# A change to a kernel

A Trainium2 kernel in Tile. Each change is traced through the code before it is run; then its result is given, and at the end why.

## The inputs

From the reference program:

~~~python
D_MODEL = 1024
BATCH = 1
SEQ = 256
DEPTH = 2
CHUNK = 64
N_META = 16
CONV_WIDTH = 31
POOL_WINDOWS = (2, 4, 8, 16)
N_POOL_GROUPS = len(POOL_WINDOWS)
POOL_GROUP = D_MODEL // N_POOL_GROUPS
D_FF = 2816
N_EXPERTS = 8
TOP_K = 2
D_FF_EXPERT = 3584
N_MIX_A = (DEPTH + 1) // 2
N_MIX_B = DEPTH // 2
N_DENSE = (DEPTH + 1) // 2
N_MOE = DEPTH // 2
RMS_EPS = 1e-6
LN_EPS = 1e-5
DEPTH_2 = 1
HEAD_DIM = 64
NSA_HEADS = 8
NSA_KV_GROUPS = 2
NSA_HPG = NSA_HEADS // NSA_KV_GROUPS
NSA_WIDTH = NSA_HEADS * HEAD_DIM
NSA_KV_WIDTH = NSA_KV_GROUPS * HEAD_DIM
CMP_LEN = 32
CMP_STRIDE = 16
CMP_HIDDEN = 2 * HEAD_DIM
SLC_BLOCK = 64
SLC_TOPN = 16
WINDOW = 512
MOBA_HEADS = 8
MOBA_WIDTH = MOBA_HEADS * HEAD_DIM
MOBA_BLOCK = 256
MOBA_TOPK = 3
TOTAL_HEADS = NSA_HEADS + MOBA_HEADS
Q_CHUNK = 32
COL_WIDTHS = (NSA_WIDTH, 6 * NSA_KV_WIDTH, 3 * NSA_HEADS, NSA_WIDTH, 3 * MOBA_WIDTH, MOBA_WIDTH, 2 * D_MODEL)
DEPTH_3 = 1
LRU_W = 256
LRU_BLOCKS = 4
LRU_BLOCK_W = LRU_W // LRU_BLOCKS
def setup_inputs(seed=0):
    out = dict(first_inputs(seed))
    for name, value in second_inputs(seed + 1).items():
        if name != "x":
            out[name + "_2"] = value
    for name, value in third_inputs(seed + 2).items():
        if name != "x":
            out[name + "_3"] = value
    return out
def setup_inputs(seed=0):
    import zlib
    import numpy as np
    out = dict(_drawn_inputs(seed))
    spreads = {}
    factors = {'cmp_pe_k_2': 8.0,
     'norm_mix_g_3': 5.151,
     'lru_ba_3': 26.22,
     'lru_bx_3': 8.0,
     'mlstm_ig_b_3': 64.0,
     'norm_ffn_g_3': 5.549,
     'final_norm_g_3': 7.673}
    for name, (base, spread) in spreads.items():
        noise = np.random.default_rng([zlib.crc32(name.encode()), seed]).standard_normal(out[name].shape)
        drawn = base * np.exp(spread * noise) if base else spread * noise
        out[name] = __import__('jax').numpy.asarray(drawn.astype(out[name].dtype))
    for name, factor in factors.items():
        out[name] = (out[name] * factor).astype(out[name].dtype)
    return out
~~~

## The kernel

This version passes the check below. Parts that the changes do not touch are left out, as marked.

~~~python
from contextlib import ExitStack
import concourse.bass as bass
import concourse.tile as tile
from concourse import mybir
F32 = mybir.dt.float32
F32R = mybir.dt.float32r
I32 = mybir.dt.int32
AF = mybir.ActivationFunctionType
OP = mybir.AluOpType
AX = mybir.AxisListType
PSUM = bass.MemoryType.PSUM
P = 128
D = 1024
KC = D // P
SEQ = 256
NMETA = 16
T0 = SEQ + NMETA
TAPS = 31
FF = 2816
NE = 8
FE = 3584
HD = 64
BIG = 1e30
def f(x):
    return x.bitcast(F32)
class Kit:
    def __init__(self, ctx, tc):
        self.tc, self.nc = tc, tc.nc
        self.rows, self.pre, self.pieces = {}, {}, 2
        self.const = ctx.enter_context(tc.tile_pool(name="const", bufs=1, reuse_waits="tile"))
        self.rawp = ctx.enter_context(tc.tile_pool(name="rawp", bufs=8))
        self.hip = ctx.enter_context(tc.tile_pool(name="hip", bufs=3))
        self.lop = ctx.enter_context(tc.tile_pool(name="lop", bufs=3))
        self.ps = ctx.enter_context(tc.tile_pool(name="ps", bufs=1, space=PSUM))
        nc = self.nc
        jp = self.const.tile([P, P], F32, name="jp")
        nc.gpsimd.iota(jp, pattern=[[1, P]], base=0, channel_multiplier=-1,
                       allow_small_or_imprecise_dtypes=True)
        self.ident = self.const.tile([P, P], F32, name="ident")
        nc.vector.tensor_scalar(self.ident, jp, 0.0, None, op0=OP.is_equal)
        self.identr = self.const.tile([P, P], F32R, name="identr")
        nc.vector.tensor_copy(self.identr, self.ident)
        self.upper = self.const.tile([P, P], F32, name="upper")
        nc.vector.tensor_scalar(self.upper, jp, 0.0, None, op0=OP.is_gt)
        self.jp = jp
        self.slots = self.const.tile([P, 2 * P], F32, name="slots")
        nc.gpsimd.iota(self.slots, pattern=[[1, 2 * P]], base=0, channel_multiplier=0,
                       allow_small_or_imprecise_dtypes=True)
        self.mean_w = self.const.tile([P, P], F32, name="mean_w")
        nc.vector.memset(self.mean_w, 1.0 / D)
        self.ones = self.const.tile([P, P], F32, name="ones")
        nc.vector.memset(self.ones, 1.0)
        self.eps = self.const.tile([P, 2], F32, name="eps")
        nc.vector.memset(self.eps[:, 0:1], 1e-6)
        nc.vector.memset(self.eps[:, 1:2], 1e-5)
    def mm_tile(self, shape, name="mm"):
        return self.ps.tile(shape, F32, tag="mm", name=name, bufs=4)
    def acc_tile(self, shape, name="acc"):
        return self.ps.tile(shape, F32, tag="acc", name=name, bufs=2)
    def tp_tile(self, shape, dt=F32, name="tp"):
        return self.ps.tile(shape, dt, tag="tp", name=name, bufs=2)
    def stream(self, parts, key=None):
        raw = self.pre.pop(key, None) if key is not None else None
        return self.parts_of(self.load(parts) if raw is None else raw)
    def load(self, parts):
        nc = self.nc
        if not isinstance(parts, (list, tuple)):
            parts = [parts]
        a = parts[0].shape[1]
        n = sum(v.shape[2] for v in parts)
        raw = self.rawp.tile([P, a, n], F32, tag="raw", name="raw")
        at = 0
        for v in parts:
            nc.sync.dma_start(raw[:, :, at:at + v.shape[2]], v)
            at += v.shape[2]
        return raw
    def parts_of(self, raw):
        nc = self.nc
        _, a, n = raw.shape
        hi = self.hip.tile([P, a, n], F32R, tag="whi", name="whi")
        lo = self.lop.tile([P, a, n], F32R, tag="wlo", name="wlo")
        step = -(-a // self.pieces)
        for k in range(0, a, step):
            ks = slice(k, min(k + step, a))
            nc.scalar.copy(hi[:, ks, :], raw[:, ks, :])
            nc.vector.tensor_sub(lo[:, ks, :], raw[:, ks, :], f(hi[:, ks, :]))
        return hi, lo
    def mm3(self, out, lhi, llo, rhi, rlo, start, stop):
        mm = self.nc.tensor.matmul
        mm(out, lhi, rhi, start=start, stop=False)
        mm(out, lhi, rlo, start=False, stop=False)
        mm(out, llo, rhi, start=False, stop=stop)
    def split(self, hi, lo, src):
        self.nc.scalar.copy(hi, src)
        self.nc.vector.tensor_sub(lo, src, f(hi))
    def row_bcast(self, pool, vec, name):
        t = pool.tile([P, D], F32, name=name)
        self.nc.gpsimd.dma_start(t, bass.AP(tensor=vec.tensor, offset=vec.offset,
                                            ap=[[0, P], [1, D]]))
        return t
    def load_vectors(self, name, queue, groups):
        nc = self.nc
        R = sum(ap.shape[0] for _, ap in groups)
        vec = self.const.tile([P, KC, R], F32, name=name)
        at = 0
        with self.tc.tile_pool(name=name + "r", bufs=1, reuse_waits="tile") as pool:
            vr = pool.tile([R, D], F32, name=name + "r")
            if any(ap.shape[1] < D for _, ap in groups):
                nc.vector.memset(vr, 0.0)
            for names, ap in groups:
                for k, n in enumerate(names):
                    self.rows[n] = vec, at + k
                queue.dma_start(vr[at:at + ap.shape[0], 0:ap.shape[1]], ap)
                at += ap.shape[0]
            tp = self.tp_tile([P, KC, 64])
            for c in range(KC):
                nc.tensor.transpose(tp[:, c, 0:R], vr[:, c * P:(c + 1) * P], self.ident[0:R, 0:R])
            nc.vector.tensor_copy(vec, tp[:, :, 0:R])
    def v(self, name, c, k=0):
        vec, r = self.rows[name]
        return vec[:, c, r + k:r + k + 1]
    def add_square(self, pool, ss, x, c, tag="sq", bufs=2):
        sq = pool.tile(list(x.shape), F32, tag=tag, name="sq", bufs=bufs)
        self.nc.scalar.activation(sq, x, AF.Square)
        self.nc.tensor.matmul(ss, self.mean_w, sq, start=c == 0, stop=c == KC - 1)
    def rstd(self, pool, r, ss):
        self.nc.scalar.activation(r, ss, AF.Sqrt, bias=self.eps[:, 0:1])
        self.nc.vector.reciprocal(r, r)
    def warm(self, func, after, square=False):
        junk = self.const.tile([1, 2], F32, name="warm", bufs=2)
        src = after[0:1, 0:1]
        if square:
            self.nc.scalar.activation(junk[:, 0:1], src, AF.Square)
            src = junk[:, 0:1]
        self.nc.scalar.activation(junk[:, 1:2], src, func)
    def gain_split(self, hi, lo, src, gain, c):
        g = self.v(gain, c)
        self.nc.scalar.activation(hi, src, AF.Copy, scale=g)
        self.nc.vector.scalar_tensor_tensor(lo, src, g, f(hi), op0=OP.mult, op1=OP.subtract)
    def row_rstd(self, pool, x, name="rr", tag="junk"):
        nc = self.nc
        ss = pool.tile([P, 2], F32, name=name)
        for i in range(2):
            junk = pool.tile([P, D], F32, tag=tag, name="junk")
            nc.scalar.activation(junk, x[:, i, :], AF.Square, accum_out=ss[:, i:i + 1])
        nc.scalar.activation(ss, ss, AF.Sqrt, bias=self.eps[:, 0:1], scale=1.0 / D)
        nc.vector.reciprocal(ss, ss)
        return ss
    def row_norm_turn(self, pool, hi, lo, x, gain, tmp=None):
        nc = self.nc
        r = self.row_rstd(pool, x)
        xn = pool.tile([P, 2, D], F32, name="xnr")
# ... lines 153 to 161 left out
    def proj_cols(self, w, hi, lo, n, evac, width=P):
        whi, wlo = w
        for j in range(whi.shape[2] // width):
            ps = self.mm_tile([P, n])
            s = slice(j * width, (j + 1) * width)
            for k in range(KC):
                self.mm3(ps[0:width], whi[:, k, s], wlo[:, k, s], hi[:, k, :], lo[:, k, :],
                         k == 0, k == KC - 1)
            evac(j, ps)
    def proj_rows(self, ws, hi, lo, evac):
        n = ws[0][0].shape[2]
        ps = [self.mm_tile([P, n], name=f"pr{i}") for i in range(2)]
        done = 0
        for whi, wlo in ws:
# ... lines 176 to 184 left out
    def turn_split(self, hi, lo, src, n):
        for c in range(n):
            tp = self.tp_tile([P, 2 * P])
            for i in range(2):
                self.nc.tensor.transpose(tp[:, i * P:(i + 1) * P], src[:, i, c * P:(c + 1) * P], self.ident)
            self.split(hi[:, c, :], lo[:, c, :], tp)
    def out_rows(self, w, hi, lo, nk, evac):
        ps = [[(self.mm_tile if i else self.acc_tile)([P, 512], name=f"po{i}{h}") for h in range(2)]
              for i in range(2)]
        for k0 in range(0, nk, 2):
            whi, wlo = self.stream(w[:, k0:k0 + 2, :])
            for k in range(2):
                for i in range(2):
                    ts = slice(i * P, (i + 1) * P)
                    for h in range(2):
                        ns = slice(h * 512, (h + 1) * 512)
                        self.mm3(ps[i][h], hi[:, k0 + k, ts], lo[:, k0 + k, ts], whi[:, k, ns],
                                 wlo[:, k, ns], k0 + k == 0, k0 + k == nk - 1)
        for i in range(2):
            for h in range(2):
                evac(i, slice(h * 512, (h + 1) * 512), ps[i][h])
def view(w):
    return w.rearrange("(k p) n -> p k n", p=P)
def first_dense(K, I, xT, r1):
    tc, nc = K.tc, K.nc
    with ExitStack() as s0:
        main = s0.enter_context(tc.tile_pool(name="l0", bufs=1, reuse_waits="tile"))
        uhi = main.tile([P, KC, T0], F32R, name="uhi")
        ulo = main.tile([P, KC, T0], F32R, name="ulo")
        r = main.tile([P, T0], F32, name="r")
        with ExitStack() as s1:
            inp = s1.enter_context(tc.tile_pool(name="inp", bufs=1, reuse_waits="tile"))
            xr = inp.tile([P, 2, D], F32, name="xr")
            mr = inp.tile([NMETA, D], F32, name="mr")
# ... lines 219 to 238 left out
        with tc.tile_pool(name="conv", bufs=1, reuse_waits="tile") as cv:
            conformer(K, I, cv, uhi, ulo, r)
        r = main.tile([P, T0], F32, name="r2")
        with tc.tile_pool(name="ffn0", bufs=1, reuse_waits="tile") as fp:
            ss = K.tp_tile([P, T0], name="ss2")
            W = view(I["conv_w_pw2"][0])
            vhi = fp.tile([P, KC, T0], F32R, name="vhi")
            vlo = fp.tile([P, KC, T0], F32R, name="vlo")
            for t in range(4):
                w = K.stream(W[:, :, t * 256:(t + 1) * 256])
                def ev(j, ps):
                    c = 2 * t + j
                    nc.vector.scalar_tensor_tensor(xT[:, c, :], ps, K.v("b_pw2", c), xT[:, c, :],
                                                   op0=OP.add, op1=OP.add)
                    K.gain_split(vhi[:, c, :], vlo[:, c, :], xT[:, c, :], "ffn0", c)
                    K.add_square(fp, ss, xT[:, c, :], c)
# ... lines 255 to 257 left out
            NF = FF // P
            own = [fp.tile([P, NF - KC, T0], F32R, name=f"h{n}") for n in ("hi", "lo")]
            hhi, hlo = ([o[:, k, :] for k in range(NF - KC)] + [u[:, k, :] for k in range(KC)]
                        for o, u in zip(own, (uhi, ulo)))
            WG, WU = view(I["ffn_w_gate"][0]), view(I["ffn_w_up"][0])
            gate_up_cols(K, fp, lambda t: WG[:, :, t * 256:(t + 1) * 256],
                         lambda t: WU[:, :, t * 256:(t + 1) * 256], vhi, vlo, r, hhi, hlo, T0)
            WD = view(I["ffn_w_down"][0])
# ... lines 266 to 283 left out
def conformer(K, I, cv, uhi, ulo, r):
    nc = K.nc
    y = cv.tile([P, KC, T0], F32, name="y")
    vec, row = K.rows["taps"]
    taps = vec[:, :, row:row + TAPS]
    t_hi = cv.tile([P, KC, TAPS], F32R, name="t_hi")
    t_lo = cv.tile([P, KC, TAPS], F32, name="t_lo")
    nc.scalar.copy(t_hi, taps)
    nc.vector.tensor_sub(t_lo, taps, f(t_hi))
    part7 = cv.tile([P, P], F32, name="part7")
    nc.vector.memset(part7, 1.0 / (7 * P))
    PC = 7
    def conv_vector(c, up):
        def tap(k):
            if k == 0:
                nc.vector.tensor_scalar(y[:, c, :], up[:, 0:T0], K.v("taps", c), K.v("b_dw", c),
                                        op0=OP.mult, op1=OP.add)
            else:
                nc.vector.scalar_tensor_tensor(y[:, c, :], up[:, k:k + T0], K.v("taps", c, k), y[:, c, :],
                                               op0=OP.mult, op1=OP.add)
        return tap
    def conv_tensor(c, h, l, taps=TAPS):
        pc = K.acc_tile([P, T0])
        for k0 in range(0, taps, PC):
            nk = min(PC, taps - k0)
            dh = cv.tile([P, PC, P], F32R, name="dh", bufs=4)
            dl = cv.tile([P, PC, P], F32R, name="dl", bufs=4)
# ... lines 311 to 319 left out
    W = view(I["conv_w_pw1"][0])
    m0 = cv.tile([P, T0], F32, name="m0")
    ups = []
    for t in range(4):
# ... lines 324 to 326 left out
        def ev_g(j, ps):
            sg = cv.tile([P, T0], F32, name="sg", bufs=2)
            nc.vector.tensor_mul(sg, ps, r)
            nc.scalar.activation(sg, sg, AF.Sigmoid, bias=K.v("b_g", 2 * t + j))
            sig[j] = sg
        def ev_a(j, ps):
            up = cv.tile([P, TAPS - 1 + T0], F32, name="up", bufs=7)
            nc.vector.memset(up[:, 0:TAPS - 1], 0.0)
            nc.vector.tensor_mul(up[:, TAPS - 1:], ps, r)
            nc.vector.scalar_tensor_tensor(up[:, TAPS - 1:], up[:, TAPS - 1:], K.v("b_a", 2 * t + j),
                                           sig[j], op0=OP.add, op1=OP.mult)
            h = l = None
            if t >= 2:
                h = cv.tile([P, TAPS - 1 + T0], F32R, name="uh", bufs=4)
                l = cv.tile([P, TAPS - 1 + T0], F32R, name="ul", bufs=4)
                K.split(h, l, up)
            ups.append((up, h, l))
# ... lines 344 to 356 left out
    ps = K.mm_tile([P, T0])
# ... lines 358 to 370 left out
    dm = cv.tile([P, T0], F32, tag="up", name="dm", bufs=7)
    nc.vector.tensor_copy(dm, dp)
    var = cv.tile([P, T0], F32, tag="up", name="var", bufs=7)
# ... lines 374 to 383 left out
def gate_up_cols(K, pool, wg_of, wu_of, uhi, ulo, r, hhi, hlo, n):
    nc = K.nc
    for t in range(FF // 256):
        wg = K.stream(wg_of(t))
        wu = K.stream(wu_of(t))
        sg = {}
        def ev_g(j, ps):
            s = pool.tile([P, n], F32, name="sgl", bufs=2)
            if r is None:
                nc.scalar.activation(s, ps, AF.Silu)
            else:
                nc.vector.tensor_mul(s, ps, r)
                nc.scalar.activation(s, s, AF.Silu)
            sg[j] = s
        def ev_u(j, ps):
            h = pool.tile([P, n], F32, name="hid", bufs=2)
            nc.vector.tensor_mul(h, ps, sg[j])
            if r is not None:
                nc.vector.tensor_mul(h, h, r)
            K.split(hhi[2 * t + j], hlo[2 * t + j], h)
        K.proj_cols(wg, uhi, ulo, n, ev_g)
        K.proj_cols(wu, uhi, ulo, n, ev_u)
def first_pool(K, I, xT, r):
    tc, nc = K.tc, K.nc
    with ExitStack() as s0:
        pp = s0.enter_context(tc.tile_pool(name="pool", bufs=1, reuse_waits="tile"))
        whi, wlo = K.stream(I["pool_w_group"][0].rearrange("g (k p) n -> p (g k) n", p=P))
        hi = pp.tile([P, KC, SEQ], F32R, name="plhi")
        lo = pp.tile([P, KC, SEQ], F32R, name="pllo")
        xg, cur = {}, {}
        for g in (3, 2, 1, 0):
            xg[g] = pp.tile([P, 2, T0], F32, name="xg", bufs=4)
# ... lines 416 to 418 left out
        for g in (3, 2, 1, 0):
# ... lines 420 to 423 left out
            while step < w:
                nxt = pp.tile([P, 2, T0], F32, name=f"pw{g}", bufs=2)
# ... lines 426 to 428 left out
        for g in (1, 0, 2, 3):
            cs = slice(2 * g, 2 * g + 2)
            d = pp.tile([P, 2, SEQ], F32, name="pd", bufs=2)
# ... lines 432 to 443 left out
class Moe:
    def __init__(self, K, I, pool, h3T, row, wr, g, i8, slots):
        self.K, self.I, self.pool, self.row = K, I, pool, row
        tc, nc = K.tc, K.nc
        self.comb = pool.tile([P, 2, NE], F32, name="comb")
        self.slot = pool.tile([P, 2, NE], F32, name="slot")
        self.rms = pool.tile([P, 2], F32, name="rms")
        self.over = pool.tile([1, 1], I32, name="over")
        self.xhi = pool.tile([P, 2, D], F32R, name="xhi")
        self.xlo = pool.tile([P, 2, D], F32R, name="xlo")
        self.iota = slots
        with ExitStack() as s:
            tmp = s.enter_context(tc.tile_pool(name="route", bufs=1, reuse_waits="tile"))
# ... lines 457 to 462 left out
            sq = tmp.tile([P, 2, 2], F32, name="sq")
            for i in range(2):
                for h in range(2):
# ... lines 466 to 471 left out
                    xr = tmp.tile([P, 512], F32, name="xr", bufs=2)
                    nc.gpsimd.tensor_mul(xr, row[:, i, ns], g[:, ns])
                    K.split(self.xhi[:, i, ns], self.xlo[:, i, ns], xr)
            for i in range(2):
                for h in range(2):
                    junk = tmp.tile([P, 512], F32, name="xr", bufs=2)
# ... lines 478 to 483 left out
    def choose(self, tmp, pl, i8):
        K = self.K
        nc = K.nc
        L = tmp.tile([P, 2, NE], F32, name="L")
        nc.vector.tensor_copy(L, pl)
        m = self.pool.tile([P, 2, 2], F32, name="m")
        ix = tmp.tile([P, 2, 2], F32, name="ix")
        oh = [self.pool.tile([P, 2, NE], F32, name=f"oh{k}") for k in range(2)]
        L2 = tmp.tile([P, 2, NE], F32, name="L2")
        t = tmp.tile([P, 2, NE], F32, name="t")
# ... lines 494 to 505 left out
        M = tmp.tile([P, 2, NE], F32, name="M")
# ... lines 507 to 513 left out
        mx = tmp.tile([P, 1], F32, name="mx")
# ... lines 515 to 520 left out
    def combine(self):
        nc, tmp, m, oh = self.K.nc, self.pool, self.m, self.oh
        e = tmp.tile([P, 2, 3], F32, name="e")
        t = tmp.tile([P, 2, NE], F32, name="tc")
# ... lines 525 to 533 left out
    def pair(self, pool, e0, base):
        K = self.K
        nc = K.nc
        sel = pool.tile([P, 2, 2 * P], F32R, name="sel", bufs=1)
        selT = pool.tile([P, 2, SEQ], F32R, name="selT", bufs=2)
        gh = pool.tile([P, KC, 2 * P], F32R, name="gh", bufs=2)
        gl = pool.tile([P, KC, 2 * P], F32R, name="gl", bufs=2)
# ... lines 541 to 553 left out
        rs = pool.tile([P, 2], F32, name="rs", bufs=2)
# ... lines 555 to 565 left out
    def expert(self, pool, e, j, gathered):
        K, I = self.K, self.I
# ... lines 568 to 571 left out
        WG, WU, WD = (view(I[n][0, e]) for n in ("moe_w_gate", "moe_w_up", "moe_w_down"))
        NB = FE // 512
        py = [K.acc_tile([P, 512], name=f"py{h}") for h in range(2)]
        down = None
        def run_down(d):
            b, hh, hl = d
            for q0 in range(0, 4, 2):
                whi, wlo = K.stream(WD[:, 4 * b + q0:4 * b + q0 + 2, :])
                for q in range(2):
                    k = 4 * b + q0 + q
                    qs = slice((q0 + q) * P, (q0 + q + 1) * P)
                    for h in range(2):
                        ns = slice(h * 512, (h + 1) * 512)
                        K.mm3(py[h], hh[:, qs], hl[:, qs], whi[:, q, ns], wlo[:, q, ns],
                              k == 0, k == 4 * NB - 1)
        for b in range(NB):
# ... lines 588 to 597 left out
            sg = pool.tile([P, 512], F32, name="msg", bufs=2)
# ... lines 599 to 606 left out
            hh = pool.tile([P, 512], F32R, name="mhh", bufs=2)
            hl = pool.tile([P, 512], F32R, name="mhl", bufs=2)
# ... lines 609 to 611 left out
        for h in range(2):
            ns = slice(h * 512, (h + 1) * 512)
            yh = pool.tile([P, 512], F32R, name="yh", bufs=1)
            yl = pool.tile([P, 512], F32R, name="yl", bufs=1)
# ... lines 616 to 623 left out
    def run(self, pool, base):
        nxt = self.pair(pool, 0, base)
        if base == 0:
            self.combine()
        for e in range(NE):
            j = e % 2
            if j == 0:
                cur = nxt
            elif e + 1 < NE:
                nxt = self.pair(pool, e + 1, base)
            self.expert(pool, e, j, cur)
def router_weights(K, I, pool):
    nc = K.nc
    wr = pool.tile([P, KC, NE], F32, name="wr")
    nc.scalar.dma_start(wr, view(I["moe_w_router"][0]))
    for c in range(KC):
        nc.vector.tensor_scalar(wr[:, c, :], wr[:, c, :], K.v("ffn1", c), None, op0=OP.mult)
    i8 = pool.tile([P, 2, NE], F32, name="i8")
    nc.gpsimd.iota(i8, pattern=[[0, 2], [1, NE]], base=0, channel_multiplier=0,
                   allow_small_or_imprecise_dtypes=True)
    return wr, K.row_bcast(pool, I["ffn_norm_g"][1], "gffn"), i8
def first_moe(K, I, h3T, row, router, routed, cap=P):
    tc, nc = K.tc, K.nc
    with ExitStack() as s0:
        pool = s0.enter_context(tc.tile_pool(name="moe", bufs=1, reuse_waits="tile"))
        moe = Moe(K, I, pool, h3T, row, *router, K.slots)
        routed()
        with tc.tile_pool(name="moe_a", bufs=1, reuse_waits="tile") as work:
            moe.run(work, 0)
        most = nc.values_load(moe.over[0:1, 0:1], min_val=0, max_val=SEQ)
        with tc.If(most > cap):
            with tc.tile_pool(name="moe_b", bufs=1, reuse_waits="tile") as work:
                moe.run(work, P)
    K.pieces = 2
def first_norm(K, I, row):
    nc = K.nc
    with K.tc.tile_pool(name="fnorm", bufs=1, reuse_waits="tile") as pool:
        g = K.row_bcast(pool, I["final_norm_g"], "gfin")
        r = K.row_rstd(pool, row)
        for i in range(2):
            nc.vector.scalar_tensor_tensor(row[:, i, :], row[:, i, :], r[:, i:i + 1], g,
                                           op0=OP.mult, op1=OP.mult)
def slopes():
    return [float(2.0 ** (-8.0 * i / 16)) for i in range(1, 17)]
def second_block(K, I, x):
    tc, nc = K.tc, K.nc
    W = view(I["w_in_2"][0])
    sl = slopes()
    with ExitStack() as s0:
        b2 = s0.enter_context(tc.tile_pool(name="b2", bufs=1, reuse_waits="tile"))
        uhi = b2.tile([P, KC, SEQ], F32R, tag="big0", name="uhi")
        ulo = b2.tile([P, KC, SEQ], F32R, tag="big1", name="ulo")
# ... lines 676 to 679 left out
        with tc.tile_pool(name="b2n", bufs=1, reuse_waits="tile") as tmp:
            K.row_norm_turn(tmp, uhi, ulo, x, "pre2")
        qa = b2.tile([P, 4, SEQ], F32, tag="f0", name="qa")
# ... lines 683 to 686 left out
        dm = b2.tile([P, 3 * P], F32, name="dm")
# ... lines 688 to 692 left out
        kT = b2.tile([P, 2, SEQ], F32, name="kT")
        vr = b2.tile([P, 2, 2, P], F32, name="vr")
        vtp = s0.enter_context(tc.tile_pool(name="b2v", bufs=1, reuse_waits="tile"))
        for b in range(2):
            w = K.stream(W[:, :, 768 + 256 * b:1024 + 256 * b])
            def ev(j, ps):
                if j == 0:
                    nc.scalar.copy(kT[:, b, :], ps)
                    return
                vt = vtp.tile([P, SEQ], F32, name="vt", bufs=1)
                nc.scalar.copy(vt, ps)
                tp = K.tp_tile([P, 2, P])
                for i in range(2):
                    nc.tensor.transpose(tp[:, i, :], vt[:, i * P:(i + 1) * P], K.ident)
                nc.vector.tensor_copy(vr[:, b], tp)
            K.proj_cols(w, uhi, ulo, SEQ, ev)
        kcT = b2.tile([P, 2, 15], F32, name="kcT")
        vblk = b2.tile([P, 8, HD], F32, name="vblk")
        with tc.tile_pool(name="b2c", bufs=1, reuse_waits="tile") as tmp:
            compress(K, I, W, tmp, uhi, ulo, kcT, vblk)
        gates = b2.tile([P, 2, 24], F32, name="gates")
        with tc.tile_pool(name="b2g", bufs=1, reuse_waits="tile") as tmp:
            def ev_gate(j, ps):
                gt = tmp.tile([24, SEQ], F32, name="gt")
                nc.scalar.activation(gt, ps[0:24], AF.Sigmoid)
                tp = K.tp_tile([P, 2, 24])
                for i in range(2):
                    nc.tensor.transpose(tp[:, i, :], gt[:, i * P:(i + 1) * P], K.ident[0:24, 0:24])
                nc.vector.tensor_copy(gates, tp)
            K.proj_cols(K.stream(W[:, :, 1280:1304]), uhi, ulo, SEQ, ev_gate, width=24)
        qb = b2.tile([P, 4, SEQ], F32, tag="f1", name="qb")
        kb = b2.tile([P, 4, SEQ], F32, tag="f2", name="kb")
        for t in range(4):
            w = K.stream(W[:, :, 1816 + 256 * t:2072 + 256 * t])
            def ev(j, ps):
                if t < 2:
                    nc.scalar.activation(qb[:, 2 * t + j, :], ps, AF.Copy, scale=HD ** -0.5)
                else:
                    nc.scalar.copy(kb[:, 2 * t - 4 + j, :], ps)
            K.proj_cols(w, uhi, ulo, SEQ, ev)
        vb = b2.tile([P, 2, 512], F32, tag="f3", name="vb")
        rows_of(K, W, 2840, uhi, ulo, lambda i, ps: nc.scalar.copy(vb[:, i, :], ps))
        oa = b2.tile([P, 2, 512], F32, tag="oa", name="oa")
        cmp_attention(K, b2, qa, kcT, vblk, gates, oa, sl)
        wk = s0.enter_context(tc.tile_pool(name="b2w", bufs=1, reuse_waits="tile"))
        ob = wk.tile([P, 2, 512], F32, tag="ob", name="ob")
# ... lines 739 to 747 left out
        z = [wk.tile([P, 2, 512], F32, tag=f"z{b}", name=f"z{b}") for b in range(2)]
        rows_of(K, W, 1304, uhi, ulo, lambda i, ps: nc.scalar.activation(z[0][:, i, :], ps, AF.Silu))
        rows_of(K, W, 3352, uhi, ulo, lambda i, ps: nc.scalar.activation(z[1][:, i, :], ps, AF.Silu))
        sg = wk.tile([P, 16, SEQ], F32, name="sgm")
        for t in range(8):
            w = K.stream(W[:, :, 3864 + 256 * t:4120 + 256 * t])
            K.proj_cols(w, uhi, ulo, SEQ,
                        lambda j, ps: nc.scalar.activation(sg[:, 2 * t + j, :], ps, AF.Sigmoid))
        yh, yl = [], []
        for b, o in enumerate((oa, ob)):
            for i in range(2):
                nc.vector.tensor_mul(o[:, i, :], o[:, i, :], z[b][:, i, :])
            yh.append(b2.tile([P, 4, SEQ], F32R, tag=f"f{2 * b}", name=f"yh{b}"))
            yl.append(b2.tile([P, 4, SEQ], F32R, tag=f"f{2 * b + 1}", name=f"yl{b}"))
            K.turn_split(yh[b], yl[b], o, 4)
        mhi = b2.tile([P, KC, SEQ], F32R, tag="big0", name="mhi")
        mlo = b2.tile([P, KC, SEQ], F32R, tag="big1", name="mlo")
        WB = [view(I["w_branch_a_2"][0]), view(I["w_branch_b_2"][0])]
        for t in range(2):
            w = [K.stream(v[:, :, t * 512:(t + 1) * 512]) for v in WB]
            for j in range(4):
                c = 4 * t + j
                s = slice(j * P, (j + 1) * P)
                ps = []
                for b in range(2):
                    ps.append(K.mm_tile([P, SEQ]))
                    for k in range(4):
                        K.mm3(ps[b], w[b][0][:, k, s], w[b][1][:, k, s], yh[b][:, k, :], yl[b][:, k, :],
                              k == 0, k == 3)
                m = [wk.tile([P, SEQ], F32, tag="s", name=f"m{b}", bufs=2) for b in range(2)]
                for b in range(2):
                    nc.vector.tensor_mul(m[b], ps[b], sg[:, 8 * b + c, :])
                nc.vector.tensor_add(m[0], m[0], m[1])
                K.split(mhi[:, c, :], mlo[:, c, :], m[0])
        r = wk.tile([P, 2, D], F32, tag="sgm", name="r")
        g = K.row_bcast(wk, I["norm_post_2"][0], "z0")
        K.out_rows(view(I["w_o_2"][0]), mhi, mlo, KC, lambda i, ns, ps: nc.scalar.copy(r[:, i, ns], ps))
        rs = K.row_rstd(wk, r, "rso", "z1")
        for i in range(2):
# ... lines 787 to 789 left out
def rows_of(K, W, c0, uhi, ulo, evac, n=512):
    step = 2048 // n
    K.proj_rows([K.stream(W[:, k:k + step, c0:c0 + n]) for k in range(0, KC, step)], uhi, ulo, evac)
def compress(K, I, W, tmp, uhi, ulo, kcT, vblk):
    nc = K.nc
    w1 = tmp.tile([P, 32, P], F32, name="w1")
    pe = tmp.tile([32, P], F32, name="pe")
    w2 = tmp.tile([P, 3, HD], F32, name="w2")
# ... lines 798 to 802 left out
    peT = tmp.tile([P, 32], F32, name="peT")
# ... lines 804 to 806 left out
    kv = tmp.tile([P, 2, SEQ], F32, name="kv")
    side = tmp.tile([P, SEQ], F32, name="side")
    def ev(j, ps):
        own = slice(j * HD, (j + 1) * HD)
        other = slice((1 - j) * HD, (2 - j) * HD)
        nc.scalar.copy(kv[own, j, :], ps[own])
        nc.vector.tensor_copy(side[other], ps[other])
        nc.scalar.dma_start(kv[own, 1 - j, :], side[other])
    K.proj_cols(K.stream(W[:, :, 512:768]), uhi, ulo, SEQ, ev)
    blk = tmp.tile([P, 32, 2, 15], F32, name="blk")
    for g in range(2):
        kg = kv[:, g, :]
        src = bass.AP(tensor=kg.tensor, offset=kg.offset, ap=[list(kg.ap[0]), [1, 32], [16, 15]])
        nc.vector.tensor_tensor(blk[:, :, g, :], src, peT[:, :, None].to_broadcast([P, 32, 15]), op=OP.add)
    ph = [K.mm_tile([P, 30], name=f"ph{b}") for b in range(2)]
    for b in range(2):
        bs = slice(b * HD, (b + 1) * HD)
        for l in range(32):
            nc.tensor.matmul(ph[b], w1[bs, l, :], blk[bs, l], start=l == 0, stop=l == 31)
    hk = tmp.tile([P, 30], F32, name="hk")
    hv = tmp.tile([P, 2, 4, 16], F32, name="hv")
    hs = tmp.tile([P, 2, 15], F32, name="hs")
# ... lines 829 to 837 left out
    own = tmp.tile([P, 8, 16], F32, name="own")
# ... lines 839 to 841 left out
    mine = tmp.tile([P, 8], F32, name="mine")
# ... lines 843 to 845 left out
def cmp_attention(K, b2, qa, kcT, vblk, gates, oa, sl):
    nc = K.nc
    with K.tc.tile_pool(name="cmpa", bufs=1, reuse_waits="tile") as tmp:
        dist = tmp.tile([P, 2, 15], F32, name="dist")
        nc.gpsimd.iota(dist, pattern=[[P, 2], [-16, 15]], base=-31, channel_multiplier=1,
                       allow_small_or_imprecise_dtypes=True)
        seen = tmp.tile([P, 2, 15], F32, name="seen")
        nc.vector.tensor_scalar(seen, dist, 0.0, None, op0=OP.is_ge)
        off = tmp.tile([P, 2, 15], F32, name="off")
        nc.vector.tensor_scalar(off, seen, 1.0, BIG, op0=OP.subtract, op1=OP.mult)
        p = tmp.tile([P, 2, 8, 16], F32, name="pc")
        nc.vector.memset(p, 0.0)
        pg = [K.mm_tile([P, 2, 4, 16], name=f"pg{g}") for g in range(2)]
        for h in range(8):
# ... lines 860 to 863 left out
            b = tmp.tile([P, 2, 15], F32, name="bias", bufs=2)
# ... lines 865 to 867 left out
        m = tmp.tile([P, 16], F32, name="mc")
# ... lines 869 to 878 left out
        for i in range(2):
            tp = K.tp_tile([P, P])
            nc.tensor.transpose(tp, p[:, i].rearrange("p h n -> p (h n)"), K.ident)
            pt = tmp.tile([P, P], F32, name="ptc", bufs=2)
# ... lines 883 to 887 left out
def attention(K, b2, dm, head, sl, o, gate, add):
    nc = K.nc
    po = [K.acc_tile([P, 8, HD], name=f"pa{i}") for i in range(2)]
    rs = b2.tile([P, 2, 8], F32, name="rs", bufs=2)
    for h in range(8):
        q, k, v = head(h)
        ps = K.mm_tile([P, 3 * P])
        nc.tensor.matmul(ps[:, 0:P], q[:, 0:P], k[:, 0:P], start=True, stop=True)
        nc.tensor.matmul(ps[:, P:], q[:, P:], k, start=True, stop=True)
        s = b2.tile([P, 3 * P], F32, name="s", bufs=2)
        nc.vector.scalar_tensor_tensor(s, dm, -sl[h], ps, op0=OP.mult, op1=OP.add)
        m = b2.tile([P, 2], F32, name="am", bufs=3)
# ... lines 900 to 906 left out
        pt = b2.tile([P, 3 * P], F32, name="pt", bufs=2)
# ... lines 908 to 915 left out
    for i in range(2):
        ov = o[:, i, :].rearrange("p (h d) -> p h d", h=8)
        c = rs[:, i, :][:, :, None].to_broadcast([P, 8, HD])
        if add:
            t = b2.tile([P, 8, HD], F32, name="ot", bufs=1)
# ... lines 921 to 924 left out
def third_mix(K, I, x):
    tc, nc = K.tc, K.nc
    W = view(I["w_in_3"][0])
    with ExitStack() as s0:
        b3 = s0.enter_context(tc.tile_pool(name="b3", bufs=1, reuse_waits="tile"))
        uhi = b3.tile([P, KC, SEQ], F32R, tag="big0", name="uhi")
        ulo = b3.tile([P, KC, SEQ], F32R, tag="big1", name="ulo")
        with tc.tile_pool(name="b3n", bufs=1, reuse_waits="tile") as tmp:
            K.row_norm_turn(tmp, uhi, ulo, x, "mix3")
        ys = [[b3.tile([P, 2, SEQ], F32R, name=f"y{n}{b}") for n in "hl"] for b in range(3)]
        def cols(c0, n, evac, width=P):
            K.proj_cols(K.stream(W[:, :, c0:c0 + n]), uhi, ulo, SEQ, evac, width)
        wk = s0.enter_context(tc.tile_pool(name="b3w", bufs=1, reuse_waits="tile"))
        causal = wk.tile([P, 3 * P], F32, name="causal")
        nc.vector.memset(causal, BIG)
        strict = wk.tile([P, 3 * P], F32, name="strict")
# ... lines 941 to 946 left out
        qk = wk.tile([P, 4, SEQ], F32, tag="q0", name="qk")
        for t in range(2):
            def ev_qk(j, ps):
                c = 2 * t + j
                pad = wk.tile([P, SEQ + 3], F32, name="pad", bufs=2)
                nc.vector.memset(pad[:, 0:3], 0.0)
                nc.scalar.copy(pad[:, 3:], ps)
                conv4(nc, pad, lambda k: K.v("m_conv", c, k), qk[:, c, :])
                nc.scalar.activation(qk[:, c, :], qk[:, c, :], AF.Silu)
            cols(512 + 256 * t, 256, ev_qk)
        nc.vector.tensor_scalar(qk[:, 0:2, :], qk[:, 0:2, :], HD ** -0.5, None, op0=OP.mult)
        gio = [wk.tile([4, SEQ], F32, name=f"g{n}") for n in "if"]
        bif = wk.tile([4, 2], F32, name="bif")
# ... lines 960 to 963 left out
        sqk = wk.tile([P, 4, SEQ], F32, tag="q1", name="sqk")
        for t in range(2):
            cols(1544 + 256 * t, 256,
                 lambda j, ps: nc.scalar.activation(sqk[:, 2 * t + j, :], ps, AF.Copy,
                                                    scale=1.0 if t else HD ** -0.5))
        sv = wk.tile([P, 2, SEQ], F32, name="sv")
        rows_of(K, W, 2056, uhi, ulo, lambda i, ps: nc.scalar.copy(sv[:, i, :], ps), n=256)
        lx = wk.tile([P, 2, SEQ + 3], F32, name="lx")
        nc.vector.memset(lx[:, :, 0:3], 0.0)
        cols(0, 256, lambda j, ps: nc.scalar.copy(lx[:, j, 3:], ps))
        mv = wk.tile([P, 2, 4, HD + 1], F32, name="mv")
        nc.vector.memset(mv[:, :, :, HD:HD + 1], 1.0)
        mo = wk.tile([P, 2, SEQ], F32, name="mo")
        def ev_vo(i, ps):
            nc.scalar.copy(mv[:, i, :, 0:HD], ps[:, 0:SEQ].rearrange("p (h d) -> p h d", h=4))
            nc.scalar.activation(mo[:, i, :], ps[:, SEQ:], AF.Sigmoid)
        rows_of(K, W, 1024, uhi, ulo, ev_vo)
        lg = wk.tile([P, 2, SEQ], F32, name="lg")
        cols(256, 256, lambda j, ps: nc.scalar.activation(lg[:, j, :], ps, AF.Gelu_apprx_tanh))
        stick_breaking(K, wk, strict, sqk, sv, ys[2])
        mlstm(K, wk, causal, qk, gio, mv, mo, ys[1])
        rg_lru(K, I, wk, lx, lg, ys[0])
        sg = {}
        for n, c0, tag in ((16, 0, "sg"), (4, 16, "q1"), (4, 20, "q0")):
            t = wk.tile([P, n, SEQ], F32, tag=tag, name=f"sg{c0}")
            for i in range(n):
                sg[c0 + i] = t[:, i, :]
        for t in range(12):
            cols(2312 + 256 * t, 256,
                 lambda j, ps: nc.scalar.activation(sg[2 * t + j], ps, AF.Sigmoid))
        mhi = b3.tile([P, KC, SEQ], F32R, tag="big0", name="mhi")
        mlo = b3.tile([P, KC, SEQ], F32R, tag="big1", name="mlo")
        w = [K.stream(view(I[n][0])) for n in ("w_out_lru_3", "w_out_mlstm_3", "w_out_sb_3")]
        mp = s0.enter_context(tc.tile_pool(name="b3m", bufs=1, reuse_waits="tile"))
        for c in range(KC):
            s = slice(c * P, (c + 1) * P)
            m = [mp.tile([P, SEQ], F32, name=f"mm{b}", bufs=2) for b in range(2)]
            for b in range(3):
                ps = K.mm_tile([P, SEQ])
                for k in range(2):
                    K.mm3(ps, w[b][0][:, k, s], w[b][1][:, k, s], ys[b][0][:, k, :], ys[b][1][:, k, :],
                          k == 0, k == 1)
                nc.vector.tensor_mul(m[min(b, 1)], ps, sg[8 * b + c])
                if b:
                    nc.vector.tensor_add(m[0], m[0], m[1])
            K.split(mhi[:, c, :], mlo[:, c, :], m[0])
        K.out_rows(view(I["w_o_3"][0]), mhi, mlo, KC,
                   lambda i, ns, ps: nc.vector.tensor_add(x[:, i, ns], x[:, i, ns], ps))
def conv4(nc, src, tap, out):
    nc.vector.tensor_scalar(out, src[:, 0:SEQ], tap(0), None, op0=OP.mult)
    for k in range(1, 4):
        nc.vector.scalar_tensor_tensor(out, src[:, k:k + SEQ], tap(k), out, op0=OP.mult, op1=OP.add)
def softplus(nc, pool, out, x, n, tag):
    p, w = x.shape[0], n
    t = [pool.tile([p, w], F32, name=f"{tag}{i}") for i in range(3)]
    z, s, s2 = t
# ... lines 1020 to 1031 left out
def stick_breaking(K, wk, strict, sqk, sv, y):
    nc = K.nc
    with K.tc.tile_pool(name="stick", bufs=1, reuse_waits="tile") as tmp:
        tri = tmp.tile([P, P], F32, name="tri")
        nc.vector.tensor_scalar(tri, K.jp, 0.0, -1.0, op0=OP.is_le, op1=OP.mult)
        neg = tmp.tile([P, P], F32, name="neg")
        nc.vector.memset(neg, -1.0)
        po = K.acc_tile([P, 2, 4, HD])
        for g in range(2):
            Z = tmp.tile([P, 2, 3 * P], F32, name="Z")
            for j in range(2):
                hs = slice(j * HD, (j + 1) * HD)
                q, k = sqk[hs, g, :], sqk[hs, 2 + g, :]
                ps = K.mm_tile([P, 3 * P])
                nc.tensor.matmul(ps[:, 0:2 * P], k[:, 0:P], q, start=True, stop=True)
                nc.tensor.matmul(ps[:, 2 * P:], k[:, P:], q[:, P:], start=True, stop=True)
                nc.vector.tensor_tensor(Z[:, j, :], ps, strict, op=OP.min)
            sp = tmp.tile([P, 2, 3 * P], F32, name="sp")
            nc.scalar.activation(sp, Z, AF.Abs)
            nc.scalar.activation(sp, sp, AF.Exp, scale=-1.0)
            nc.scalar.activation(sp, sp, AF.Ln, bias=1.0)
            nc.vector.scalar_tensor_tensor(sp, Z, 0.0, sp, op0=OP.max, op1=OP.add)
            ps = K.mm_tile([P, 2, 2 * P])
            nc.tensor.matmul(ps, tri, sp[:, :, 0:2 * P], start=True, stop=False)
            nc.tensor.matmul(ps[:, :, P:], neg, sp[:, :, 2 * P:], start=False, stop=True)
            nc.vector.tensor_add(Z[:, :, 0:2 * P], Z[:, :, 0:2 * P], ps)
            ps = K.mm_tile([P, 2, P])
            nc.tensor.matmul(ps, tri, sp[:, :, 2 * P:], start=True, stop=True)
            nc.vector.tensor_add(Z[:, :, 2 * P:], Z[:, :, 2 * P:], ps)
# ... lines 1061 to 1067 left out
        hc = tmp.tile([P, 2, SEQ], F32, name="hc")
        nc.scalar.copy(hc, po.rearrange("p i h d -> p i (h d)"))
        K.turn_split(y[0], y[1], hc, 2)
def mlstm(K, wk, causal, qk, gio, mv, mo, y):
    nc = K.nc
    with K.tc.tile_pool(name="mlstm", bufs=1, reuse_waits="tile") as tmp:
        g = {n: tmp.tile([4, SEQ], F32, name=f"ml_{n}") for n in ("lf", "F")}
# ... lines 1075 to 1077 left out
        for n, tag in (("a", "mls0"), ("M", "mls1"), ("en", "mls2")):
            g[n] = tmp.tile([4, SEQ], F32, tag=tag, name=f"ml_{n}")
# ... lines 1080 to 1090 left out
        ae = tmp.tile([P, 2, 2, 4], F32, name="ae")
        nc.vector.tensor_copy(ae, tp)
        po = [K.acc_tile([P, 4, HD + 1], name=f"pm{i}") for i in range(2)]
        pick = tmp.tile([4, 4, P], F32, name="pick")
        nc.vector.tensor_copy(pick, K.ident[0:4, 0:4][:, :, None].to_broadcast([4, 4, P]))
        for h in range(4):
            pm = K.mm_tile([P, SEQ])
            nc.tensor.matmul(pm, pick[:, h, :], g["M"], start=True, stop=True)
            e = tmp.tile([P, 3 * P], F32, name="e", bufs=2)
# ... lines 1100 to 1113 left out
        hb = tmp.tile([P, 2, SEQ], F32, name="hb")
        for i in range(2):
            d = tmp.tile([P, 4], F32, name="den", bufs=2)
# ... lines 1117 to 1126 left out
def rg_lru(K, I, wk, lx, lg, y):
    nc = K.nc
    with K.tc.tile_pool(name="lru", bufs=1, reuse_waits="tile") as tmp:
        gw = tmp.tile([P, 2, 2, P], F32, name="gw")
# ... lines 1131 to 1135 left out
        lam = tmp.tile([P, 2], F32, name="lam")
        vec, r0 = K.rows["lru_lam"]
        nc.vector.tensor_scalar(lam, vec[:, 0:2, r0], -1.0, None, op0=OP.mult)
        cl = tmp.tile([P, 2], F32, name="cl")
        softplus(nc, tmp, cl, lam, 2, "lrs")
        nc.vector.tensor_scalar(cl, cl, -8.0, None, op0=OP.mult)
        xa = tmp.tile([P, 2, SEQ], F32, name="xa")
        for c in range(2):
            conv4(nc, lx[:, c, :], lambda k: K.v("lru_conv", c, k), xa[:, c, :])
        for c in range(2):
            t = {n: tmp.tile([P, SEQ], F32, name=f"lr_{n}", bufs=1) for n in "riav"}
# ... lines 1147 to 1161 left out
def third_ffn(K, I, x, out):
    tc, nc = K.tc, K.nc
    with ExitStack() as s0:
        fp = s0.enter_context(tc.tile_pool(name="ffn3", bufs=1, reuse_waits="tile"))
        uhi = fp.tile([P, KC, SEQ], F32R, name="uhi")
        ulo = fp.tile([P, KC, SEQ], F32R, name="ulo")
        with tc.tile_pool(name="ffn3n", bufs=1, reuse_waits="tile") as tmp:
            K.row_norm_turn(tmp, uhi, ulo, x, "ffn3")
        hp = s0.enter_context(tc.tile_pool(name="ffn3h", bufs=1, reuse_waits="tile"))
        NF = FF // P
        hhi = hp.tile([P, NF, SEQ], F32R, name="hhi")
        hlo = hp.tile([P, NF, SEQ], F32R, name="hlo")
        W = view(I["w_ffn_in_3"][0])
# ... lines 1175 to 1179 left out
    with tc.tile_pool(name="last", bufs=1, reuse_waits="tile") as tmp:
# ... lines 1181 to 1186 left out
def body(tc, I, out):
    with ExitStack() as ctx:
        K = Kit(ctx, tc)
        cols = ctx.enter_context(ExitStack())
        cp = cols.enter_context(tc.tile_pool(name="cols", bufs=1, side="right"))
        xT = cp.tile([P, KC, T0], F32, name="xT")
        r1 = cp.tile([P, T0], F32, name="r1")
        first_dense(K, I, xT, r1)
        cp = cols.enter_context(tc.tile_pool(name="cols2", bufs=1, side="right", reuse_waits="tile"))
        router = router_weights(K, I, cp)
        first_pool(K, I, xT, r1)
        rows = ctx.enter_context(tc.tile_pool(name="rows", bufs=1, reuse_waits="tile"))
        row = rows.tile([P, 2, D], F32, name="row")
# ... lines 1200 to 1204 left out
_INS = (
# ... lines 1206 to 1214 left out
def kernel(**inputs):
# ... lines 1216 to 1219 left out
    arrays, I = {}, {}
    for name in _INS:
        a = np.ascontiguousarray(inputs[name])
        arrays[f"in_{name}_dram"] = a
        I[name] = nc.dram_tensor(f"in_{name}_dram", a.shape, mybir.dt.from_np(a.dtype),
                                 kind="ExternalInput").ap()
    out = nc.dram_tensor("out_0_dram", (1, SEQ, D), F32, kind="ExternalOutput").ap()
# ... lines 1227 to 1231 left out
~~~

## The check

Each version is built for the chip and then run in the instruction-level simulator with its race detector on. The run must end, and the outputs must be finite and agree with the reference within bounds. A version can fail by a data race, a semaphore race, a deadlock, NaN or inf, wrong values, a read of memory that it has not written, or a refusal by the build. The simulator fills memory that was never written with NaN and refuses most reads of bytes that still belong to an earlier tile. Tile gives a tile its slot at its first write; tiles of one tag take their slots in the order in which the code first writes them, while other ready work may be reordered; a deadlock over slots is found when the kernel is built. The race detector takes semaphore waits and drains, with what follows from them, as order. Queue order serves between TensorE's matmuls and transposes, except in the row-tile case below; on another engine it does not order a compute instruction's write after an earlier compute instruction's read, whatever the distance. It also counts as data races, when nothing orders them, two engines on one PSUM bank and 32-partition quadrant, reads included; two matmuls from different row tiles of one tiling mode into one bank and quadrant; and two Pool instructions in which different Q7 cores both read or both write the same 16 partitions, the cores being counted from each operand's start partition. A wait on an engine's compute instruction covers its earlier compute instructions. Most reads of SBUF or PSUM bytes last written under another tensor's name are refused, padding included.

## Change 1, to the kernel above

~~~diff
--- before.py
+++ after.py
@@ -28,9 +28,9 @@
         self.tc, self.nc = tc, tc.nc
         self.rows, self.pre, self.pieces = {}, {}, 2
         self.const = ctx.enter_context(tc.tile_pool(name="const", bufs=1, reuse_waits="tile"))
-        self.rawp = ctx.enter_context(tc.tile_pool(name="rawp", bufs=8))
+        self.rawp = ctx.enter_context(tc.tile_pool(name="rawp", bufs=9))
         self.hip = ctx.enter_context(tc.tile_pool(name="hip", bufs=3))
-        self.lop = ctx.enter_context(tc.tile_pool(name="lop", bufs=3))
+        self.lop = ctx.enter_context(tc.tile_pool(name="lop", bufs=2))
         self.ps = ctx.enter_context(tc.tile_pool(name="ps", bufs=1, space=PSUM))
         nc = self.nc
         jp = self.const.tile([P, P], F32, name="jp")
~~~

### Trace

1. The hunk, line by line.
 - `rawp` goes from `bufs=8` to `bufs=9`: tag `raw`, F32, one more staging slot for `load`.
 - `hip` is context and stays at `bufs=3`: tag `whi`.
 - `lop` goes from `bufs=3` to `bufs=2`: tag `wlo`, F32R, one residual slot fewer for `parts_of`.
 - No PSUM bank, semaphore, shape or index is altered.

2. Space. Does the ninth raw slot overflow SBUF? The largest stream shapes are `W[:, :, t * 256:(t + 1) * 256]` = 8·256 = 2048 elements, `w[:, k0:k0 + 2, :]` = 2·1024 = 2048, `rows_of` with n=512 = 4·512 = 2048, and `WB` slices = 4·512 = 2048. Each is 8192 bytes per partition for raw, hi and lo alike. The change is +8192 in `rawp` and -8192 in `lop`, a net of 0 bytes. The total is unchanged, so this closes by arithmetic.

3. The raw slot. `raw = self.rawp.tile(...)` is written by `nc.sync.dma_start(raw[:, :, at:at + v.shape[2]], v)` and read by `nc.scalar.copy(hi[:, ks, :], raw[:, ks, :])` and `nc.vector.tensor_sub(lo[:, ks, :], ...)`. Nine slots only let a load start earlier; each has its own writer before its readers. Operand engines and memories are the same as before. No fault lies here.

4. The `wlo` slot: how many are live at once? A `wlo` is taken at its first `tensor_sub` and freed only after its last matmul reader. Some of the printed users, one at a time:
 - `out_rows`: `whi, wlo = self.stream(...)` is used within one k0 trip, one live. With two slots, trip k0=4 waits for the matmuls of k0=0, which need nothing later. It proceeds.
 - `gate_up_cols`: `wg` and `wu`, two live. At t=1, `wg` waits for the last matmul of `wg` at t=0, which is ready. It proceeds.
 - `rows_of`: `range(0, KC, step)` with n=512 gives step 4 and two streams; with n=256 it gives step 8 and one. Two fit.
 - `second_block`: `w = [K.stream(v[:, :, t * 512:(t + 1) * 512]) for v in WB]`, two entries. At t=1 the first waits for t=0, j=3. It proceeds.
 - `run_down`: one live per q0 trip. The gate and up part of `expert` is left out; nothing is concluded from it.

5. `third_mix`: `w = [K.stream(view(I[n][0])) for n in ("w_out_lru_3", "w_out_mlstm_3", "w_out_sb_3")]` makes three streams in a row, each [128, 2, 1024]. All three are read in every c trip: `K.mm3(ps, w[b][0][:, k, s], w[b][1][:, k, s], ...)` for b = 0, 1, 2. So w[0][1], w[1][1] and w[2][1] must coexist from c=0 to c=7, against two slots.

6. By hand. lo of w[0] takes one slot and lo of w[1] the other, once earlier weights are released. lo of w[2] needs a slot, and the earliest release is lo of w[0], after its matmul at c=7, b=0, k=1. Can that matmul run early, before lo of w[2] exists?
 - At c=0, b=2, `mm(out, lhi, rhi, ...)` and `mm(out, lhi, rlo, ...)` need only hi, which has three slots. `mm(out, llo, rhi, ...)` needs lo of w[2], so this `ps` never finishes and keeps an `mm` slot.
 - At c=1, b=2 the same holds: a second `mm` slot is kept.
 - `m` has `bufs=2` per name. At c=2, `m[0]` needs the slot of c=0, which is freed only after `K.split(mhi[:, c, :], mlo[:, c, :], m[0])`, behind the add of b=2. So the `ps` of c=2, b=0 cannot be evacuated, and likewise for b=1.
 - The four `mm` slots are then all held: c=0 b=2, c=1 b=2, c=2 b=0, c=2 b=1. Tiles of a tag are first written in code order, so c=7 is unreachable even with reordering.
 The cycle is closed: lo of w[2] → last read of w[0] lo at c=7 → `ps` and `m` slots → evacuation of c=0, b=2 → lo of w[2].

7. Does the larger `rawp` help? No: the w[2] raw data can wait in its slot, but the residual still needs a `wlo` slot.

8. Ranking. Space and staging close. The three-way hold in `third_mix` depends on no timing and blocks every schedule. Since slots are assigned while the kernel is built, the forecast is a deadlock over `wlo` slots found at the build, before any value is computed.

Verdict before the run: it deadlocks (chance of passing: 2 in 100).

### Result

The version deadlocked.

~~~text
DeadlockException: Deadlock detected!
Tile whi_23402 (needed by I-23404, InstTensorCopy from kernel.py::85) is waiting for a slot of tag 'whi' (without tag= or offset=, a tile's tag is its name) of pool 'hip' (bufs=3); all of that tag's slots are held by whi_23131, whi_23139, whi_23147.
Tile wlo_23148 (needed by I-23150, InstTensorTensor from kernel.py::86) is waiting for a slot of tag 'wlo' (without tag= or offset=, a tile's tag is its name) of pool 'lop' (bufs=2); all of that tag's slots are held by wlo_23132, wlo_23140.
Tile mm0_23216 (needed by I-23225, InstTensorTensor from kernel.py::1006) is waiting for a slot of tag 'mm0' (without tag= or offset=, a tile's tag is its name) of pool 'b3m' (bufs=2); all of that tag's slots are held by mm0_23156, mm0_23186.
Tile mm_23235 (needed by I-23236, InstMatmult from kernel.py::90) is waiting for a slot of tag 'mm' (without tag= or offset=, a tile's tag is its name) of pool 'ps' (bufs=4); all of that tag's slots are held by mm_23175, mm_23205, mm_23218, mm_23226.
Tile mm1_23217 (needed by I-23233, InstTensorTensor from kernel.py::1006) is waiting for a slot of tag 'mm1' (without tag= or offset=, a tile's tag is its name) of pool 'b3m' (bufs=2); all of that tag's slots are held by mm1_23157, mm1_23187.
Tile raw_23855 (needed by I-23856, InstDMACopy from kernel.py::74) is waiting for a slot of tag 'raw' (without tag= or offset=, a tile's tag is its name) of pool 'rawp' (bufs=9); all of that tag's slots are held by raw_23145, raw_23400, raw_23432, raw_23464, raw_23496, raw_23599, raw_23607, raw_23727, raw_23735.
If the tiles on a line above must be live at the same time, raise bufs= for their tag or give some of them another tag.
  line 1227, in kernel: with tile.TileContext(nc) as tc:
~~~

## Trying a fix

Steps 5 and 6 found it: `wlo_23148` is the third residual, refused because `wlo_23132` and `wlo_23140` fill `lop` (bufs=2); `mm_23175` and `mm_23205` are the unfinished b=2 sums. One repair is to need at most two residuals together; restoring `bufs=3` would add 8192 bytes.

~~~diff
--- before.py
+++ after.py
@@ -994,13 +994,15 @@
         mhi = b3.tile([P, KC, SEQ], F32R, tag="big0", name="mhi")
         mlo = b3.tile([P, KC, SEQ], F32R, tag="big1", name="mlo")
-        w = [K.stream(view(I[n][0])) for n in ("w_out_lru_3", "w_out_mlstm_3", "w_out_sb_3")]
+        WO = [view(I[n][0]) for n in ("w_out_lru_3", "w_out_mlstm_3", "w_out_sb_3")]
         mp = s0.enter_context(tc.tile_pool(name="b3m", bufs=1, reuse_waits="tile"))
         for c in range(KC):
-            s = slice(c * P, (c + 1) * P)
+            if c % 2 == 0:
+                whi, wlo = K.stream([v[:, :, c * P:(c + 2) * P] for v in WO])
             m = [mp.tile([P, SEQ], F32, name=f"mm{b}", bufs=2) for b in range(2)]
             for b in range(3):
+                s = slice((2 * b + c % 2) * P, (2 * b + c % 2 + 1) * P)
                 ps = K.mm_tile([P, SEQ])
                 for k in range(2):
-                    K.mm3(ps, w[b][0][:, k, s], w[b][1][:, k, s], ys[b][0][:, k, :], ys[b][1][:, k, :],
+                    K.mm3(ps, whi[:, k, s], wlo[:, k, s], ys[b][0][:, k, :], ys[b][1][:, k, :],
                           k == 0, k == 1)
                 nc.vector.tensor_mul(m[min(b, 1)], ps, sg[8 * b + c])
~~~

Each stream now packs 256 columns of all three weights: 2·768 elements, 6144 bytes, inside the 8192-byte slots. One `wlo` serves two c trips, so its last reader depends on no later residual. Column (2b + c % 2)·P picks the same weights, so the sums keep their operands and order. The pool total is unchanged. The remaining risk is a second hold in the left-out lines of `third_ffn`, which the first deadlock may have hidden; its printed helpers hold at most two. Chance of passing: 92 in 100.

The patched version passed the check.

The pass confirms that two `wlo` slots suffice once the three slices share one tile, and settles the doubt raised with the patch about the left-out lines of `third_ffn`; the patched version was not run on a chip. The patch cures the fault and keeps both lines of the change. It gives up splitting all three whole matrices before the `c` loop, and issues twelve smaller loads instead of three. No other place needs mending.

## Why change 1 failed

The rule, that a tile waits for a released slot of its tag, stands in the message. `third_mix` collected three `wlo` tiles and read all three in every `c` trip, so `lop` had to offer three slots. In the kernel before the change, `bufs=3` protected these lines; the cut to two set off the fault. The ninth `raw` slot has no part in it.

On a chip. The build stops while the instructions are being ordered, so no program exists and nothing reaches a chip.

The trace in hindsight. The forecast was right. Steps 5 and 6 decided it, and the message confirms their chain through `ps` and `m`.

Step 4 concluded nothing about the left-out gate and up part of `expert`; the patched version keeps two `wlo` slots and leaves that method alone, so that doubt is settled. Step 2's conclusion that the ninth raw slot does not overflow SBUF is borne out by the patched version, which keeps both pool sizes of the change and builds.

To carry over. When a pool's `bufs` is lowered, find for each tag the tiles that are held together, in a list or under separate names. Where they outnumber the slots, ask whether the last read of a held tile can run before the waiting tile is written. If it cannot, as here, where the `mm` and `m` slots stop the loop at `c=2`, the build deadlocks.
